# A change to a kernel

A Trainium2 kernel in Tile. Each change is traced through the code before it is run; then its result is given, and at the end why.

## The inputs

From the reference program:

~~~python
D_MODEL = 1024
BATCH = 1
SEQ = 512
DEPTH = 2
N_HEADS = 16
HEAD_DIM = D_MODEL // N_HEADS
Q_BLOCK = 128
POOL_WINDOWS = (2, 4, 8, 16)
N_POOL_GROUPS = len(POOL_WINDOWS)
POOL_CH = D_MODEL // N_POOL_GROUPS
N_EXPERTS = 32
N_EXPERT_GROUPS = 4
EXPERTS_PER_GROUP = N_EXPERTS // N_EXPERT_GROUPS
TOPK_GROUPS = 1
TOP_K = 2
D_FF_EXPERT = D_MODEL // 2
EXPERT_BLOCK = 256
N_MIXERS = 2
N_ATTN = (DEPTH + 1) // 2
N_POOL = DEPTH // 2
RMS_EPS = 1e-6
kernel_name = "fox_pool_interleaved_grouped_moe_adaln"
_drawn_inputs = setup_inputs
def setup_inputs(seed: int = 0) -> dict:
    key = jax.random.key(seed)
    ks = jax.random.split(key, 20)
    D, H, E, Fd = D_MODEL, N_HEADS, N_EXPERTS, D_FF_EXPERT
    nrm = lambda k, shape, s: jax.random.normal(k, shape, jnp.float32) * s
    return {
        "x": nrm(ks[0], (BATCH, SEQ, D), 1.0),
        "c": nrm(ks[1], (BATCH, D), 1.0),
        "norm_mix_g": 1.0 + nrm(ks[2], (DEPTH, D), 0.05),
        "norm_ffn_g": 1.0 + nrm(ks[3], (DEPTH, D), 0.05),
        "ada_w": nrm(ks[4], (DEPTH, D, 6 * D), 0.5 * D ** -0.5),
        "ada_b": nrm(ks[5], (DEPTH, 6 * D), 0.01),
        "attn_w_in": nrm(ks[6], (N_ATTN, D, 3 * D + H), D ** -0.5),
        "attn_f_bias": 2.0 + nrm(ks[7], (N_ATTN, H), 0.5),
        "attn_w_o": nrm(ks[8], (N_ATTN, D, D), D ** -0.5),
        "pool_w": nrm(ks[9], (N_POOL, N_POOL_GROUPS, POOL_CH, POOL_CH), POOL_CH ** -0.5),
        "pool_scale": 0.5 + nrm(ks[10], (N_POOL, D), 0.1),
        "router_w": nrm(ks[11], (D, E), D ** -0.5),
        "router_bias": nrm(ks[12], (E,), 0.01),
        "exp_w1": nrm(ks[13], (DEPTH, E, D, Fd), D ** -0.5),
        "exp_w3": nrm(ks[14], (DEPTH, E, D, Fd), D ** -0.5),
        "exp_w2": nrm(ks[15], (DEPTH, E, Fd, D), Fd ** -0.5),
        "norm_final_g": 1.0 + nrm(ks[16], (D,), 0.05),
    }
def setup_inputs(seed=0):
    import zlib
    import numpy as np
    out = dict(_drawn_inputs(seed))
    spreads = {}
    factors = {}
    for name, (base, spread) in spreads.items():
        noise = np.random.default_rng([zlib.crc32(name.encode()), seed]).standard_normal(out[name].shape)
        drawn = base * np.exp(spread * noise) if base else spread * noise
        out[name] = __import__('jax').numpy.asarray(drawn.astype(out[name].dtype))
    for name, factor in factors.items():
        out[name] = (out[name] * factor).astype(out[name].dtype)
    return out
~~~

## The kernel

This version passes the check below. Parts that the changes do not touch are left out, as marked.

~~~python
from contextlib import ExitStack
import concourse.bass as bass
import concourse.tile as tile
from concourse import mybir
from concourse.bass import ds
from concourse.masks import make_identity
from concourse._compat import with_exitstack
F32 = mybir.dt.float32
F32R = mybir.dt.float32r
BF16 = mybir.dt.bfloat16
I32 = mybir.dt.int32
AF = mybir.ActivationFunctionType
OP = mybir.AluOpType
AX = mybir.AxisListType
ENG = mybir.EngineType
PSUM = bass.MemoryType.PSUM
NEG = -3.0e38
EPS = 1e-6
D = 1024
T = 512
NT = 4
H = 16
NE = 32
NP = NE // 2
WINDOWS = (2, 4, 8, 16)
FRONT_SLOTS = 6
MORE_SLOTS = 6
W8 = 4
def raw(src, offset, ap):
    return bass.AP(tensor=src.tensor, offset=src.offset + offset, ap=ap)
class Stream:
    def __init__(self, nc):
        self.nc = nc
        self.pools = []
        self.free = []
        self.items = []
        self.next = 0
        self.live = {}
    def add_pool(self, pool, n):
        self.pools.append(pool)
        self.free.append(n)
    def add(self, key, src):
        self.items.append((key, src))
    def pump(self):
        while self.next < len(self.items) and any(self.free):
            i = next(i for i, n in enumerate(self.free) if n)
            key, src = self.items[self.next]
            self.next += 1
            self.free[i] -= 1
            t = self.pools[i].tile([128, 2048], F32, name="w", tag="w")
            n = 1
            for s in src.shape[1:]:
                n *= s
            dst = t[:, :n]
            if len(src.shape) == 3:
                dst = dst.rearrange("p (a b) -> p a b", b=src.shape[2])
            self.nc.sync.dma_start(dst, src)
            self.live[key] = (t, i)
    def get(self, key):
        return self.live[key][0]
    def done(self, *keys):
        for key in keys:
            self.free[self.live.pop(key)[1]] += 1
        self.pump()
# ... lines 65 to 71 left out
):
    nc = tc.nc
    V, S, PE, G = nc.vector, nc.scalar, nc.tensor, nc.gpsimd
    const = ctx.enter_context(tc.tile_pool(name="const", bufs=1))
    ring = ctx.enter_context(tc.tile_pool(name="ring", bufs=FRONT_SLOTS))
    psum = ctx.enter_context(tc.tile_pool(name="psum", bufs=2, space=PSUM))
    dram = ctx.enter_context(tc.tile_pool(name="dram", bufs=1, space=bass.MemoryType.DRAM))
    def bank(tag):
        return psum.tile([128, 512], F32, name=tag, tag=tag)
    xs = const.tile([128, NT, D], F32, name="xs")
    cc = const.tile([128, 8], F32, name="cc")
# ... lines 83 to 85 left out
    def ada_item(l, ch, j):
        stream.add(("ada", l, ch, j), ada_w[l, :, 2048 * ch:2048 * ch + 2048].rearrange(
            "(p j) n -> p j n", j=8)[:, j, :])
    def in_item(name, col):
        stream.add((name,), attn_w_in[0, :, col:col + 256].rearrange("(p j) n -> p j n", j=8))
    def expert_items(l, i):
        e0 = 2 * i
        for name, w in (("w1", exp_w1), ("w3", exp_w3)):
            for a in range(2):
                for ab in range(2):
                    stream.add((name, l, i, ab, a), w[l, e0 + ab].rearrange(
                        "(p j) f -> p (j f)", j=8)[:, 2048 * a:2048 * a + 2048])
        for a in range(2):
            for ab in range(2):
                stream.add(("w2", l, i, ab, a), exp_w2[l, e0 + ab].rearrange(
                    "(p j) d -> p (j d)", j=4)[:, 2048 * a:2048 * a + 2048])
# ... lines 102 to 109 left out
    for hf in range(2):
# ... lines 111 to 120 left out
    ident = const.tile([128, 128], F32, name="ident")
    make_identity(nc, ident)
    ones_f = const.tile([128, 128], F32, name="ones_f")
    V.memset(ones_f, 1.0)
    ones_b = const.tile([128, 128], BF16, name="ones_b")
    V.memset(ones_b, 1.0)
    tri_s = const.tile([128, 128], BF16, name="tri_s")
    G.affine_select(tri_s, ones_b, pattern=[[1, 128]], compare_op=OP.is_ge, fill=0.0, base=-1,
                    channel_multiplier=-1)
    iota = const.tile([128, 128], F32, name="iota")
    G.iota(iota, pattern=[[1, 128]], base=0, channel_multiplier=0, allow_small_or_imprecise_dtypes=True)
    w8 = const.tile([128, 8], F32, name="w8")
    G.iota(w8, pattern=[[-1, 8]], base=8, channel_multiplier=0, allow_small_or_imprecise_dtypes=True)
    rw = const.tile([128, 8, NE], F32, name="rw")
    nc.scalar.dma_start(rw, router_w.rearrange("(p j) e -> p j e", j=8))
    rbias = const.tile([128, NE], F32, name="rbias")
    nc.scalar.dma_start(rbias, raw(router_bias, 0, [[0, 128], [1, NE]]))
    eps = const.tile([128, 1], F32, name="eps")
    V.memset(eps, EPS)
    modT = [const.tile([128, 6, 8], F32, name=f"modT{l}") for l in range(2)]
    rstd = const.tile([128, NT], F32, name="rstd")
    ssq = const.tile([128, NT], F32, name="ssq")
    ada_ps = {}
    def ada_piece(l, ch, j):
        if j == 0:
            ada_ps[l] = bank("c")
        ps = ada_ps[l]
# ... lines 148 to 152 left out
        if j == 7:
            row = front.tile([128, 512], F32, name="row", tag="row")
# ... lines 155 to 171 left out
    def spread(l, v, halves, scratch):
        for h in range(2):
            dg = scratch()
            V.tensor_tensor(dg, ident[:, None, :].to_broadcast([128, 4, 128]),
                            modT[l][:, v, 4 * h:4 * h + 4, None].to_broadcast([128, 4, 128]), OP.mult)
            ps = bank("t")
            PE.matmul(ps, ones_f, dg.rearrange("p j n -> p (j n)"), start=True, stop=True)
            pv = ps.rearrange("p (j n) -> p n j", j=4)
            for n, dst in enumerate(halves):
                w = 128 // len(halves)
                dv = dst.rearrange("p (n j) -> p n j", j=8)[:, :, 4 * h:4 * h + 4]
                if n % 2 == 0:
                    S.copy(dv, pv[:, w * n:w * n + w, :])
                else:
                    V.tensor_copy(dv, pv[:, w * n:w * n + w, :])
    def rms(t, junk):
        S.activation(junk, xs[:, t, :], AF.Square, accum_out=ssq[:, t:t + 1])
        S.activation(rstd[:, t:t + 1], ssq[:, t:t + 1], AF.Sqrt, bias=eps, scale=1.0 / D)
        V.reciprocal(rstd[:, t:t + 1], rstd[:, t:t + 1])
    def turned(src, dst):
        for a in range(2):
            ps = bank("t")
            for j in range(4):
                PE.transpose(ps[:, 128 * j:128 * j + 128], src[:, 4 * a + j::8], ident)
            pv = ps.rearrange("p (j t) -> p j t", j=4)
            if a:
                V.tensor_copy(dst[:, 4:8, :], pv)
            else:
                S.copy(dst[:, 0:4, :], pv)
    fstack = ExitStack()
    front = fstack.enter_context(tc.tile_pool(name="front", bufs=1))
    crep = front.tile([128, 8, 32], F32, name="crep")
    adab = front.tile([128, 2, 6, 8], F32, name="adab")
    gains = front.tile([128, 2, 3, 8], F32, name="gains")
# ... lines 206 to 210 left out
    fb = front.tile([128, H], F32, name="fb")
    nc.scalar.dma_start(fb, raw(attn_f_bias, 0, [[0, 128], [1, H]]))
    wf = front.tile([128, 8, H], F32, name="wf")
    nc.scalar.dma_start(wf, attn_w_in[0, :, 3 * D:3 * D + H].rearrange("(p j) n -> p j n", j=8))
    tri_i = front.tile([128, 128], F32, name="tri_i")
    G.affine_select(tri_i, ones_f, pattern=[[1, 128]], compare_op=OP.is_ge, fill=0.0, base=0,
                    channel_multiplier=-1)
    cmask = front.tile([128, 128], F32, name="cmask")
# ... lines 219 to 221 left out
    def f4(shape):
        return front.tile([128] + shape, F32, name="f4", tag="f4", bufs=6)
    S.activation(cc, cc, AF.Silu)
    V.tensor_copy(crep, cc[:, :, None].to_broadcast([128, 8, 32]))
    raw_hT = front.tile([128, 8, T], F32, name="oT", tag="oT")
# ... lines 227 to 233 left out
    hThi = front.tile([128, 8, T], F32R, name="hThi", tag="hi")
    hTlo = front.tile([128, 8, T], F32R, name="hTlo", tag="lo")
# ... lines 236 to 240 left out
    fl = front.tile([128, NT, H], F32, name="fl")
    fa = front.tile([128, NT, H], F32, name="fa")
# ... lines 243 to 250 left out
    S.activation(fa, fa, AF.Exp, scale=-1.0)
    S.activation(fa, fa, AF.Ln, bias=1.0)
    V.scalar_tensor_tensor(fl, fl, 0.0, fa, op0=OP.min, op1=OP.subtract)
    Fq = front.tile([128, NT, H], F32, name="Fq")
# ... lines 255 to 263 left out
    FT = f4([T])[:H]
    S.activation(FT, psT[:H, :], AF.Copy, scale=-1.0)
    Fd = dram.tile([H, T], F32, name="Fd")
    nc.scalar.dma_start(Fd, FT)
    def split(shape, tag):
        hi = front.tile([128] + shape, F32R, name=tag + "h", tag="W8", bufs=W8)
        lo = front.tile([128] + shape, F32R, name=tag + "l", tag="W8", bufs=W8)
        return hi, lo
    def three(ps, lh, rh, first, last):
        (ah, al), (bh, bl) = lh, rh
        for n, (a, b) in enumerate(((ah, bh), (al, bh), (ah, bl))):
            PE.matmul(ps, a, b, start=first and n == 0, stop=last and n == 2)
    oT = front.tile([128, 8, T], F32, name="oT", tag="oT")
    QK = {}
    def project(hp):
        g2, hq = divmod(hp, 2)
        if hq == 0:
# ... lines 281 to 285 left out
            vs = front.tile([128, NT, 256], F32, name="vs", tag="vs", bufs=2)
# ... lines 287 to 296 left out
        hi, lo = split([2, 8, 128], "wqk")
# ... lines 298 to 303 left out
        for n, nm in enumerate("qk"):
# ... lines 305 to 307 left out
            ph = front.tile([128, T], F32R, name=nm + "h", tag=nm + "h", bufs=2)
            pl = front.tile([128, T], F32R, name=nm + "l", tag=nm + "l", bufs=2)
# ... lines 310 to 313 left out
    def attend(hp):
        vs = QK["v", hp // 2]
        hq = hp % 2
        (qh, ql), (kh, kl) = QK["q", hp], QK["k", hp]
# ... lines 318 to 320 left out
        for qt in range(NT):
# ... lines 322 to 332 left out
            mx = front.tile([128, 2], F32, name="mx", bufs=2)
            V.tensor_reduce(mx, sb[:, :, :n], AX.X, OP.max, negate=True)
            ls = front.tile([128, 2], F32, name="ls", bufs=2)
# ... lines 336 to 359 left out
    oThi = front.tile([128, 8, T], F32R, name="oThi", tag="hi")
    oTlo = front.tile([128, 8, T], F32R, name="oTlo", tag="lo")
# ... lines 362 to 366 left out
    for hf in range(2):
        wo = []
        for a in range(2):
            w = stream.get(("wo", hf, a)).rearrange("p (j n) -> p j n", j=4)
            hi, lo = split([4, 512], "wo")
            S.copy(hi, w)
            V.tensor_sub(lo, w, hi.bitcast(F32))
            stream.done(("wo", hf, a))
            wo.append((hi, lo))
        for t in range(NT):
            ps = bank("h")
            hs = slice(512 * hf, 512 * hf + 512)
            ts = slice(128 * t, 128 * t + 128)
            for j in range(8):
                hi, lo = wo[j // 4]
                three(ps, (oThi[:, j, ts], oTlo[:, j, ts]), (hi[:, j % 4, :], lo[:, j % 4, :]), j == 0, j == 7)
            tmp = f4([512])
            V.tensor_mul(tmp, ps, vecG[:, hs])
            G.tensor_add(xs[:, t, hs], xs[:, t, hs], tmp)
    fstack.close()
    if MORE_SLOTS:
        ring2 = ctx.enter_context(tc.tile_pool(name="ring2", bufs=MORE_SLOTS))
        stream.add_pool(ring2, MORE_SLOTS)
    mt = ctx.enter_context(tc.tile_pool(name="mt", bufs=1))
    stream.pump()
    def b4():
        return mt.tile([128, D], F32, name="b4", tag="b4", bufs=2)
    def u2(tag, bufs, shape, dt=F32):
        return mt.tile([128] + shape, dt, name=tag, tag=tag, bufs=bufs)
    def xgT():
        return mt.tile([128, 8, 128], F32, name="xgT", tag="xgT", bufs=2)
    rwA = mt.tile([128, 8, NE], F32, name="rwA")
    def route(l):
        gt = mt.tile([128, D], F32, name="gt", tag="gt")
        spread(l, 5, [gt], lambda: u2("s", 1, [4, 128]))
        A, sh = modT[l][:, 4, :], modT[l][:, 3, :]
        V.tensor_tensor(rwA, rw, A[:, :, None].to_broadcast([128, 8, NE]), OP.mult)
        shr = xgT()
        V.tensor_copy(shr, sh[:, :, None].to_broadcast([128, 8, 128]))
        psl = bank("c")
        for j in range(8):
            PE.matmul(psl[:, :NE], shr[:, j, :], rw[:, j, :], start=j == 0, stop=j == 7)
        cst = mt.tile([128, NE], F32, name="cst", tag="cst")
        V.tensor_copy(cst, psl[:, :NE])
        hi = mt.tile([128, NT, D], F32R, name="hi", tag="hi")
        lo = mt.tile([128, NT, D], F32R, name="lo", tag="lo")
        psl = bank("c")
        lg = mt.tile([128, NT, NE], F32, name="lg", tag="lg")
        for t in range(NT):
            rms(t, b4())
            xT = xgT()
            turned(xs[:, t, :], xT)
            S.activation(hi[:, t, :], xs[:, t, :], AF.Copy, scale=rstd[:, t:t + 1])
            V.scalar_tensor_tensor(lo[:, t, :], xs[:, t, :], rstd[:, t:t + 1], hi[:, t, :].bitcast(F32),
                                   op0=OP.mult, op1=OP.subtract)
            for j in range(8):
                PE.matmul(psl[:, NE * t:NE * t + NE], xT[:, j, :], rwA[:, j, :], start=j == 0, stop=j == 7)
            V.scalar_tensor_tensor(lg[:, t, :], psl[:, NE * t:NE * t + NE], rstd[:, t:t + 1], cst,
                                   op0=OP.mult, op1=OP.add)
        def sm(name, shape, dt=F32):
            return mt.tile(shape, dt, name=name, tag=name)
        sc = sm("sc", [128, NT, NE])
        se = sm("se", [128, 16, 8])
        e1 = sm("e1", [128, 16, 8])
        e2 = sm("e2", [128, 16, 8])
        m1 = sm("m1", [128, 16])
        m2 = sm("m2", [128, 16])
        mw = sm("mw", [128, 16])
        mg = sm("mg", [128, 4])
        S.activation(sc, lg, AF.Sigmoid)
        V.tensor_tensor(se.rearrange("p (t g) e -> p t (g e)", g=4), sc,
                        rbias[:, None, :].to_broadcast([128, NT, NE]), OP.add)
        w8b = w8[:, None, :].to_broadcast([128, 16, 8])
        def first_max(src, n, best, hot, wide, weight):
            V.tensor_reduce(best, src, AX.X, OP.max)
            bb = best[:, :, None].to_broadcast(wide)
            V.tensor_tensor(hot, src, bb, OP.is_equal)
            V.tensor_tensor(hot, hot, weight, OP.mult)
            mx = mw[:, :wide[1]]
            V.tensor_reduce(mx, hot, AX.X, OP.max)
            V.tensor_tensor(hot, hot, mx[:, :, None].to_broadcast(wide), OP.is_equal)
        first_max(se, 8, m1, e1, [128, 16, 8], w8b)
        V.scalar_tensor_tensor(se, e1, NEG, se, op0=OP.mult, op1=OP.add)
        first_max(se, 8, m2, e2, [128, 16, 8], w8b)
        V.tensor_add(e1, e1, e2)
        V.tensor_add(m1, m1, m2)
        m14 = m1.rearrange("p (t g) -> p t g", g=4)
        g4 = m2.rearrange("p (t g) -> p t g", g=4)
        first_max(m14, 4, mg, g4, [128, 4, 4], w8[:, None, :4].to_broadcast([128, 4, 4]))
        M = sm("M", [128, NT, NE], BF16)
        Mv = M.rearrange("p t (g e) -> p (t g) e", e=8)
        V.tensor_tensor(Mv, e1, m2[:, :, None].to_broadcast([128, 16, 8]), OP.mult)
        gate = sm("gate", [128, NT, NE])
        den = sm("den", [128, NT])
        V.tensor_tensor(gate, sc, M, OP.mult)
        V.tensor_reduce(den, gate, AX.X, OP.add)
        V.reciprocal(den, den)
        V.tensor_tensor(gate, gate, den[:, :, None].to_broadcast([128, NT, NE]), OP.mult)
        psr = bank("c")
        for t in range(NT):
            for u in range(t + 1):
                PE.matmul(psr[:, NE * t:NE * t + NE], tri_s if u == t else ones_b, M[:, u, :],
                          start=u == 0, stop=u == t)
        for u in range(NT):
            PE.matmul(psr[:, NE * NT:NE * NT + NE], ones_b, M[:, u, :], start=u == 0, stop=u == NT - 1)
        rank = sm("rank", [128, NT, NE])
        V.scalar_tensor_tensor(rank, psr[:, :NE * NT].rearrange("p (t e) -> p t e", e=NE), 1024.0, M,
                               op0=OP.add, op1=OP.mult)
        V.tensor_scalar(rank, rank, 1024.0, None, op0=OP.subtract)
        cnt = sm("cnt", [128, NP + 1])
        cnti = sm("cnti", [128, NP + 1], I32)
        V.tensor_reduce(cnt[:, :NP], psr[:, NE * NT:NE * NT + NE].rearrange("p (i a) -> p i a", a=2),
                        AX.X, OP.max)
        V.tensor_reduce(cnt[:, NP:], cnt[:, :NP], AX.X, OP.max)
        V.tensor_copy(cnti, cnt)
        return dict(l=l, gt=gt, hi=hi, lo=lo, gate=gate, rank=rank, cnt=cnti)
    def gather(R, rank, gate, io):
        P = u2("P", 1, [NT, 2, 64], F32R)
        wide = [128, NT, 2, 64]
        V.tensor_tensor(P, io[:, None, None, :].to_broadcast(wide), rank[:, :, :, None].to_broadcast(wide),
                        OP.is_equal)
        Pg = u2("Pg", 1, [NT, 2, 64])
        V.tensor_tensor(Pg, P.bitcast(F32), gate[:, :, :, None].to_broadcast(wide), OP.mult)
        pc = [bank("c"), bank("c")]
        for t in range(NT):
            lh = P[:, t].rearrange("p a s -> p (a s)")
            for part in ("hi", "lo"):
                for hf in range(2):
                    PE.matmul(pc[hf], lh, R[part][:, t, 512 * hf:512 * hf + 512],
                              start=t == 0 and part == "hi", stop=t == 3 and part == "lo")
        xg = b4().rearrange("s (j p) -> s j p", j=8)
        S.copy(xg[:, :, :64], pc[0].rearrange("s (p j) -> s j p", j=8))
        V.tensor_copy(xg[:, :, 64:], pc[1].rearrange("s (p j) -> s j p", j=8))
        return dict(P=P, Pg=Pg, xg=xg)
    def modulated(R, X):
        xT = xgT()
        A, sh = modT[R["l"]][:, 4, :], modT[R["l"]][:, 3, :]
        for a in range(2):
            ps = bank("t")
            for j in range(4):
                PE.transpose(ps[:, 128 * j:128 * j + 128], X["xg"][:, 4 * a + j, :], ident)
            for k in range(4):
                j = 4 * a + k
                src = ps[:, 128 * k:128 * k + 128]
                if a:
                    V.tensor_scalar(xT[:, j, :], src, A[:, j:j + 1], sh[:, j:j + 1], op0=OP.mult, op1=OP.add)
                else:
                    S.activation(xT[:, j, :], src, AF.Identity, scale=A[:, j:j + 1], bias=sh[:, j:j + 1])
        X["xT"] = xT
    def slots(X):
        P, Pg = X["P"], X["Pg"]
        pt = bank("t")
        for t in range(NT):
            PE.transpose(pt[:, 128 * t:128 * t + 128], P[:, t].rearrange("p a s -> p (a s)").bitcast(F32), ident)
        PT = u2("PT", 3, [NT, 128], F32R)
        S.copy(PT, pt.rearrange("s (t k) -> s t k", t=NT))
        pg = bank("t")
        for t in range(NT):
            PE.matmul(pg[:, 0:1], Pg[:, t].rearrange("p a s -> p (a s)"), ones_f[:, 0:1],
                      start=t == 0, stop=t == 3)
        gs = mt.tile([128, 1], F32, name="gs", tag="gs", bufs=4)
        V.tensor_copy(gs, pg[:, 0:1])
        X["PT"], X["gs"] = PT, gs
    def up(X, wt):
        p1, p3 = bank("h"), bank("h")
        for name, ps in (("w1", p1), ("w3", p3)):
            for j in range(8):
                for ab in range(2):
                    r = slice(64 * ab, 64 * ab + 64)
                    PE.matmul(ps[r, :], X["xT"][:, j, r], wt(name, ab, j), start=j == 0, stop=j == 7)
        s = mt.tile([128, 512], F32, name="s", tag="s")
        S.activation(s, p1, AF.Silu)
        g = u2("g", 2, [4, 128])
        V.tensor_tensor(g, s.rearrange("s (p j) -> s j p", j=4), p3.rearrange("s (p j) -> s j p", j=4), OP.mult)
        X["g"] = g
    def turn(X):
        ps = bank("t")
        for j in range(4):
            PE.transpose(ps[:, 128 * j:128 * j + 128], X["g"][:, j, :], ident)
        gT = u2("gT", 2, [4, 128])
        V.tensor_copy(gT, ps.rearrange("p (j t) -> p j t", j=4))
        X["gT"] = gT
    def down(R, X, wt):
        yh = mt.tile([128, D], F32R, name="yh", tag="yh")
        yl = mt.tile([128, D], F32R, name="yl", tag="yl")
        for hf in range(2):
            hs = slice(512 * hf, 512 * hf + 512)
            py = bank("y")
            for j in range(4):
                for ab in range(2):
                    r = slice(64 * ab, 64 * ab + 64)
                    PE.matmul(py[r, :], X["gT"][:, j, r], wt("w2", ab, j)[:, hs], start=j == 0, stop=j == 3)
            y = u2("y", 1, [512])
            V.scalar_tensor_tensor(y, py, X["gs"], R["gt"][:, hs], op0=OP.mult, op1=OP.mult)
            S.copy(yh[:, hs], y)
            V.tensor_sub(yl[:, hs], y, yh[:, hs].bitcast(F32))
        X["y"] = (yh, yl)
    def combine(X):
        yh, yl = X["y"]
        for hf in range(2):
            for t in range(NT):
                hs = slice(512 * hf, 512 * hf + 512)
                ps = bank("c")
                PE.matmul(ps, X["PT"][:, t, :], yh[:, hs], start=True, stop=False)
                PE.matmul(ps, X["PT"][:, t, :], yl[:, hs], start=False, stop=True)
                V.tensor_add(xs[:, t, hs], xs[:, t, hs], ps)
    BUSY = [ENG.PE, ENG.DVE, ENG.Activation]
    def experts(R):
        l = R["l"]
        def wt(i):
            def get(name, ab, j):
                if name == "w2":
                    return stream.get((name, l, i, ab, j // 2))[:, 1024 * (j % 2):1024 * (j % 2) + 1024]
                return stream.get((name, l, i, ab, j // 4))[:, 512 * (j % 4):512 * (j % 4) + 512]
            return get
        def sl(a, i):
            return a[:, :, 2 * i:2 * i + 2]
        def pick(i):
            return gather(R, sl(R["rank"], i), sl(R["gate"], i), iota[:, :64])
        def prepare(Z):
            modulated(R, Z)
            slots(Z)
        X = pick(0)
        prepare(X)
        for i in range(NP):
            up(X, wt(i))
            v = nc.values_load(R["cnt"][0:1, i:i + 1], min_val=0, max_val=T, engines=BUSY)
            with tc.If(v > 64):
                Z = gather(R, sl(R["rank"], i), sl(R["gate"], i), iota[:, 64:])
                prepare(Z)
                up(Z, wt(i))
                turn(Z)
            stream.done(*[(n, l, i, ab, a) for n in ("w1", "w3") for a in range(2) for ab in range(2)])
            last = i + 1 == NP
            Xn = None if last else pick(i + 1)
            turn(X)
            if not last:
                modulated(R, Xn)
            down(R, X, wt(i))
            if not last:
                slots(Xn)
            combine(X)
            with tc.If(v > 64):
                down(R, Z, wt(i))
                combine(Z)
            stream.done(*[("w2", l, i, ab, a) for a in range(2) for ab in range(2)])
            X = Xn
        top = nc.values_load(R["cnt"][0:1, NP:NP + 1], min_val=0, max_val=T,
                             engines=BUSY + [ENG.Pool, ENG.SP])
        with tc.If(top > 128):
            with tc.For_i(0, NP, 1) as p:
                v = nc.values_load(R["cnt"][0:1, ds(p, 1)], min_val=0, max_val=T, engines=BUSY + [ENG.Pool, ENG.SP])
                with tc.If(v > 128):
                    rk = mt.tile([128, NT, 2], F32, name="rk", tag="rk")
                    gk = mt.tile([128, NT, 2], F32, name="gk", tag="gk")
                    V.tensor_scalar(rk, R["rank"][:, :, ds(p * 2, 2)], 128.0, None, op0=OP.subtract)
                    V.tensor_copy(gk, R["gate"][:, :, ds(p * 2, 2)])
                    with tc.For_i(0, 6, 1):
                        def fetch(name, ab, j):
                            if name == "w2":
                                w = mt.tile([128, 1024], F32, name="b4", tag="b4", bufs=2)
                                src = exp_w2[l, ds(p * 2 + ab, 1)].rearrange(
                                    "o (p j) d -> p (o j) d", j=4)[:, j, :]
                                G.dma_start(w, src)
                                return w
                            w = mt.tile([128, 1024], F32, name="b4", tag="b4", bufs=2)
                            src = (exp_w1 if name == "w1" else exp_w3)[l, ds(p * 2 + ab, 1)].rearrange(
                                "o (p j) f -> p (o j) f", j=8)[:, j, :]
                            G.dma_start(w[:, :512], src)
                            return w[:, :512]
                        Z = gather(R, rk, gk, iota[:, :64])
                        prepare(Z)
                        up(Z, fetch)
                        turn(Z)
                        down(R, Z, fetch)
                        combine(Z)
                        V.tensor_scalar(rk, rk, 64.0, None, op0=OP.subtract)
    experts(route(0))
    Bm = [u2("PT", 3, [4, 128]), u2("PT", 3, [4, 128])]
    Bs = u2("PT", 3, [4, 128])
    den1 = mt.tile([128, 128], F32, name="den1", tag="den1")
    for g, win in enumerate(WINDOWS):
        b = Bm[0][:, g, :]
        G.affine_select(b, ones_f, pattern=[[1, 128]], compare_op=OP.is_ge, fill=0.0, base=0,
                        channel_multiplier=-1)
        G.affine_select(b, b, pattern=[[-1, 128]], compare_op=OP.is_ge, fill=0.0, base=win - 1,
                        channel_multiplier=1)
        V.tensor_scalar(den1, iota, 1.0, float(win), op0=OP.add, op1=OP.min)
        V.reciprocal(den1, den1)
        V.tensor_mul(Bm[1][:, g, :], b, den1)
        V.scalar_tensor_tensor(b, b, 1.0 / win, ident, op0=OP.mult, op1=OP.subtract)
        V.tensor_sub(Bm[1][:, g, :], Bm[1][:, g, :], ident)
        V.memset(Bs[:, g, :], 1.0 / win)
        G.affine_select(Bs[:, g, :], Bs[:, g, :], pattern=[[-1, 128]], compare_op=OP.is_ge, fill=0.0,
                        base=win - 1 - 128, channel_multiplier=1)
    A = [u2("g", 2, [512]) for _ in range(2)]
    sh = [u2("gT", 2, [512]) for _ in range(2)]
    gm = mt.tile([128, D], F32, name="gt", tag="gt")
    for v, dst in ((1, A), (0, sh), (2, [gm])):
        spread(1, v, dst, lambda: u2("s", 1, [4, 128]))
    pw = stream.get(("pw",))
    prev = None
    for t in range(NT):
        tag = ("yh", "yl")[t % 2]
        h = mt.tile([128, D], F32, name=tag, tag=tag)
        tmp = b4()
        rms(t, tmp)
        for k in range(2):
            ks = slice(512 * k, 512 * k + 512)
            V.scalar_tensor_tensor(h[:, ks], xs[:, t, ks], rstd[:, t:t + 1], A[k], op0=OP.mult, op1=OP.mult)
            V.tensor_add(h[:, ks], h[:, ks], sh[k])
        pT = xgT()
        for a in range(2):
            ps = bank("t")
            for k in range(4):
                cidx = 4 * a + k
                g = cidx // 2
                cs = slice(128 * cidx, 128 * cidx + 128)
                PE.matmul(ps[:, 128 * k:128 * k + 128], h[:, cs], Bm[1 if t == 0 else 0][:, g, :],
                          start=True, stop=t == 0)
                if t:
                    PE.matmul(ps[:, 128 * k:128 * k + 128], prev[96:128, cs], Bs[96:128, g, :],
                              start=False, stop=True)
            pv = ps.rearrange("p (j t) -> p j t", j=4)
            if a:
                V.tensor_copy(pT[:, 4:8, :], pv)
            else:
                S.copy(pT[:, 0:4, :], pv)
        for hf in range(2):
            ps = bank("h")
            hs = slice(512 * hf, 512 * hf + 512)
            for g in range(2):
                for k in range(2):
                    gi = 2 * hf + g
                    PE.matmul(ps[:, 256 * g:256 * g + 256], pT[:, 2 * gi + k, :],
                              pw[:, 512 * gi + 256 * k:512 * gi + 256 * k + 256], start=k == 0, stop=k == 1)
            V.tensor_mul(tmp[:, hs], ps, gm[:, hs])
            V.tensor_add(xs[:, t, hs], xs[:, t, hs], tmp[:, hs])
        prev = h
    stream.done(("pw",))
    experts(route(1))
    fg = xgT().rearrange("p j t -> p (j t)")
    G.dma_start(fg, raw(norm_final_g, 0, [[0, 128], [1, D]]))
    for t in range(NT):
        o = b4()
        rms(t, o)
        V.scalar_tensor_tensor(o, xs[:, t, :], rstd[:, t:t + 1], fg, op0=OP.mult, op1=OP.mult)
        nc.sync.dma_start(out[0, 128 * t:128 * t + 128, :], o)
_INS = ['x', 'c', 'norm_mix_g', 'norm_ffn_g', 'ada_w', 'ada_b', 'attn_w_in', 'attn_f_bias', 'attn_w_o',
        'pool_w', 'pool_scale', 'router_w', 'router_bias', 'exp_w1', 'exp_w3', 'exp_w2', 'norm_final_g']
def kernel(**inputs):
    import numpy as np
    import concourse.bacc as bacc
    from concourse.bass_utils import run_bass_kernel_spmd
    nc = bacc.Bacc("TRN2", target_bir_lowering=False, num_devices=1)
    arrays, args = {}, []
    for name in _INS:
        a = np.ascontiguousarray(inputs[name])
        arrays[f"in_{name}_dram"] = a
        args.append(nc.dram_tensor(f"in_{name}_dram", a.shape, mybir.dt.from_np(a.dtype),
                                   kind="ExternalInput").ap())
    args.append(nc.dram_tensor("out_0_dram", (1, T, D), F32, kind="ExternalOutput").ap())
    with tile.TileContext(nc) as tc:
        kernel_body(tc, *args)
    r = run_bass_kernel_spmd(nc, [arrays], core_ids=[0])
    return r.results[0]["out_0_dram"]
~~~

## The check

Each version is built for the chip and then run in the instruction-level simulator with its race detector on. The run must end, and the outputs must be finite and agree with the reference within bounds. A version can fail by a data race, a semaphore race, a deadlock, NaN or inf, wrong values, a read of memory that it has not written, or a refusal by the build. The simulator fills memory that was never written with NaN and refuses most reads of bytes that still belong to an earlier tile. Tile gives a tile its slot at its first write; tiles of one tag take their slots in the order in which the code first writes them, while other ready work may be reordered; a deadlock over slots is found when the kernel is built.

## Change 1, to the kernel above

~~~diff
--- before.py
+++ after.py
@@ -24,7 +24,7 @@
 NP = NE // 2
 WINDOWS = (2, 4, 8, 16)
 FRONT_SLOTS = 6
-MORE_SLOTS = 6
+MORE_SLOTS = 7
 W8 = 4
 def raw(src, offset, ap):
     return bass.AP(tensor=src.tensor, offset=src.offset + offset, ap=ap)
@@ -389,8 +389,6 @@
         stream.add_pool(ring2, MORE_SLOTS)
     mt = ctx.enter_context(tc.tile_pool(name="mt", bufs=1))
     stream.pump()
-    def b4():
-        return mt.tile([128, D], F32, name="b4", tag="b4", bufs=2)
     def u2(tag, bufs, shape, dt=F32):
         return mt.tile([128] + shape, dt, name=tag, tag=tag, bufs=bufs)
     def xgT():
@@ -408,16 +406,17 @@
             PE.matmul(psl[:, :NE], shr[:, j, :], rw[:, j, :], start=j == 0, stop=j == 7)
         cst = mt.tile([128, NE], F32, name="cst", tag="cst")
         V.tensor_copy(cst, psl[:, :NE])
-        hi = mt.tile([128, NT, D], F32R, name="hi", tag="hi")
-        lo = mt.tile([128, NT, D], F32R, name="lo", tag="lo")
+        hi = mt.tile([128, NT, 8, 128], F32R, name="hi", tag="hi")
+        lo = mt.tile([128, NT, 8, 128], F32R, name="lo", tag="lo")
         psl = bank("c")
         lg = mt.tile([128, NT, NE], F32, name="lg", tag="lg")
         for t in range(NT):
-            rms(t, b4())
+            rms(t, u2("y", 1, [D], BF16))
             xT = xgT()
             turned(xs[:, t, :], xT)
-            S.activation(hi[:, t, :], xs[:, t, :], AF.Copy, scale=rstd[:, t:t + 1])
-            V.scalar_tensor_tensor(lo[:, t, :], xs[:, t, :], rstd[:, t:t + 1], hi[:, t, :].bitcast(F32),
+            xv = xs[:, t, :].rearrange("s (p j) -> s j p", j=8)
+            S.activation(hi[:, t], xv, AF.Copy, scale=rstd[:, t:t + 1])
+            V.scalar_tensor_tensor(lo[:, t], xv, rstd[:, t:t + 1], hi[:, t].bitcast(F32),
                                    op0=OP.mult, op1=OP.subtract)
             for j in range(8):
                 PE.matmul(psl[:, NE * t:NE * t + NE], xT[:, j, :], rwA[:, j, :], start=j == 0, stop=j == 7)
@@ -462,6 +461,9 @@
         V.tensor_reduce(den, gate, AX.X, OP.add)
         V.reciprocal(den, den)
         V.tensor_tensor(gate, gate, den[:, :, None].to_broadcast([128, NT, NE]), OP.mult)
+        ghl = sm("ghl", [128, NT, NE, 2], F32R)
+        V.tensor_copy(ghl[:, :, :, 0], gate)
+        V.tensor_sub(ghl[:, :, :, 1], gate, ghl[:, :, :, 0].bitcast(F32))
         psr = bank("c")
         for t in range(NT):
             for u in range(t + 1):
@@ -473,60 +475,110 @@
         V.scalar_tensor_tensor(rank, psr[:, :NE * NT].rearrange("p (t e) -> p t e", e=NE), 1024.0, M,
                                op0=OP.add, op1=OP.mult)
         V.tensor_scalar(rank, rank, 1024.0, None, op0=OP.subtract)
-        cnt = sm("cnt", [128, NP + 1])
-        cnti = sm("cnti", [128, NP + 1], I32)
-        V.tensor_reduce(cnt[:, :NP], psr[:, NE * NT:NE * NT + NE].rearrange("p (i a) -> p i a", a=2),
-                        AX.X, OP.max)
-        V.tensor_reduce(cnt[:, NP:], cnt[:, :NP], AX.X, OP.max)
+        cnt = sm("cnt", [128, NE + NP + 1])
+        cnti = sm("cnti", [128, NE + NP + 1], I32)
+        V.tensor_copy(cnt[:, :NE], psr[:, NE * NT:NE * NT + NE])
+        V.tensor_reduce(cnt[:, NE:NE + NP], cnt[:, :NE].rearrange("p (i a) -> p i a", a=2), AX.X, OP.max)
+        V.tensor_reduce(cnt[:, NE + NP:], cnt[:, :NE], AX.X, OP.max)
         V.tensor_copy(cnti, cnt)
-        return dict(l=l, gt=gt, hi=hi, lo=lo, gate=gate, rank=rank, cnt=cnti)
-    def gather(R, rank, gate, io):
+        return dict(l=l, gt=gt, hi=hi, lo=lo, ghl=ghl, rank=rank, cnt=cnti)
+    def shifted(R, ps, xT, j):
+        A, sh = modT[R["l"]][:, 4, j:j + 1], modT[R["l"]][:, 3, j:j + 1]
+        if j % 2:
+            V.tensor_scalar(xT[:, j, :], ps, A, sh, op0=OP.mult, op1=OP.add)
+        else:
+            S.activation(xT[:, j, :], ps, AF.Identity, scale=A, bias=sh)
+    def gather(R, rank, ghl, io):
         P = u2("P", 1, [NT, 2, 64], F32R)
         wide = [128, NT, 2, 64]
         V.tensor_tensor(P, io[:, None, None, :].to_broadcast(wide), rank[:, :, :, None].to_broadcast(wide),
                         OP.is_equal)
-        Pg = u2("Pg", 1, [NT, 2, 64])
-        V.tensor_tensor(Pg, P.bitcast(F32), gate[:, :, :, None].to_broadcast(wide), OP.mult)
-        pc = [bank("c"), bank("c")]
-        for t in range(NT):
-            lh = P[:, t].rearrange("p a s -> p (a s)")
-            for part in ("hi", "lo"):
-                for hf in range(2):
-                    PE.matmul(pc[hf], lh, R[part][:, t, 512 * hf:512 * hf + 512],
-                              start=t == 0 and part == "hi", stop=t == 3 and part == "lo")
-        xg = b4().rearrange("s (j p) -> s j p", j=8)
-        S.copy(xg[:, :, :64], pc[0].rearrange("s (p j) -> s j p", j=8))
-        V.tensor_copy(xg[:, :, 64:], pc[1].rearrange("s (p j) -> s j p", j=8))
-        return dict(P=P, Pg=Pg, xg=xg)
-    def modulated(R, X):
+        P = P.rearrange("p t a s -> p t (a s)")
         xT = xgT()
-        A, sh = modT[R["l"]][:, 4, :], modT[R["l"]][:, 3, :]
         for a in range(2):
-            ps = bank("t")
-            for j in range(4):
-                PE.transpose(ps[:, 128 * j:128 * j + 128], X["xg"][:, 4 * a + j, :], ident)
+            ps = bank("c")
             for k in range(4):
-                j = 4 * a + k
-                src = ps[:, 128 * k:128 * k + 128]
-                if a:
-                    V.tensor_scalar(xT[:, j, :], src, A[:, j:j + 1], sh[:, j:j + 1], op0=OP.mult, op1=OP.add)
-                else:
-                    S.activation(xT[:, j, :], src, AF.Identity, scale=A[:, j:j + 1], bias=sh[:, j:j + 1])
-        X["xT"] = xT
+                pk = ps[:, 128 * k:128 * k + 128]
+                for t in range(NT):
+                    PE.matmul(pk, R["hi"][:, t, 4 * a + k, :], P[:, t], start=t == 0, stop=False)
+                    PE.matmul(pk, R["lo"][:, t, 4 * a + k, :], P[:, t], start=False, stop=t == 3)
+                shifted(R, pk, xT, 4 * a + k)
+        return dict(P=P, xT=xT, ghl=ghl)
     def slots(X):
-        P, Pg = X["P"], X["Pg"]
+        P = X["P"]
         pt = bank("t")
         for t in range(NT):
-            PE.transpose(pt[:, 128 * t:128 * t + 128], P[:, t].rearrange("p a s -> p (a s)").bitcast(F32), ident)
-        PT = u2("PT", 3, [NT, 128], F32R)
+            PE.transpose(pt[:, 128 * t:128 * t + 128], P[:, t].bitcast(F32), ident)
+        PT = u2("PT", 4, [NT, 128], F32R)
         S.copy(PT, pt.rearrange("s (t k) -> s t k", t=NT))
         pg = bank("t")
+        n = X["ghl"].shape[2]
         for t in range(NT):
-            PE.matmul(pg[:, 0:1], Pg[:, t].rearrange("p a s -> p (a s)"), ones_f[:, 0:1],
-                      start=t == 0, stop=t == 3)
+            PE.matmul(pg[:, :n], P[:, t], X["ghl"][:, t, :], start=t == 0, stop=t == 3)
         gs = mt.tile([128, 1], F32, name="gs", tag="gs", bufs=4)
-        V.tensor_copy(gs, pg[:, 0:1])
+        if n == 2:
+            V.tensor_reduce(gs, pg[:, :2], AX.X, OP.add)
+        else:
+            V.tensor_reduce(gs[:64], pg[:64, :2], AX.X, OP.add)
+            V.tensor_reduce(gs[64:], pg[64:, 2:4], AX.X, OP.add)
         X["PT"], X["gs"] = PT, gs
+    def gather1(R, rank, ghl):
+        P = u2("P", 1, [NT, 2, 64], F32R)
+        wide = [128, NT, 2, 64]
+        V.tensor_tensor(P, iota[:, None, None, 64:].to_broadcast(wide),
+                        rank[:, :, None, None].to_broadcast(wide), OP.is_equal)
+        P = P.rearrange("p t a s -> p t (a s)")
+        xT = xgT()[:, :, :64]
+        ps = bank("c")
+        for j in range(8):
+            pk = ps[:, 64 * j:64 * j + 64]
+            for t in range(NT):
+                PE.matmul(pk, R["hi"][:, t, j, :], P[:, t, :64], start=t == 0, stop=False)
+                PE.matmul(pk, R["lo"][:, t, j, :], P[:, t, :64], start=False, stop=t == 3)
+            shifted(R, pk, xT, j)
+        return dict(P=P, xT=xT, ghl=ghl)
+    def up1(X, wt, ab):
+        ps = bank("h")
+        for n, name in enumerate(("w1", "w3")):
+            for j in range(8):
+                w = wt(name, ab, j).rearrange("p (f q) -> p f q", q=4)
+                for qh in range(2):
+                    PE.matmul(ps[64 * qh:64 * qh + 64, 256 * n:256 * n + 256], X["xT"][:, j, :],
+                              w[:, :, 2 * qh:2 * qh + 2], start=j == 0, stop=j == 7)
+        s = u2("s", 1, [256])
+        S.activation(s, ps[:, :256], AF.Silu)
+        g = u2("g", 2, [2, 128])
+        V.tensor_tensor(g, s.rearrange("s (p q) -> s q p", q=2),
+                        ps[:, 256:].rearrange("s (p q) -> s q p", q=2), OP.mult)
+        pt = bank("t")
+        for q in range(2):
+            PE.transpose(pt[:, 128 * q:128 * q + 128], g[:, q, :], ident)
+        gT = mt.tile([128, 2, 2, 64], F32, name="gTz", tag="gTz", bufs=2)
+        V.tensor_copy(gT, pt[:, :256].rearrange("p (q h s) -> p h q s", q=2, h=2))
+        X["gT"] = gT.rearrange("p h q s -> p (h q) s")
+    def down1(R, X, wt, ab):
+        yh = mt.tile([128, 512], F32R, name="yh", tag="yh")
+        yl = mt.tile([128, 512], F32R, name="yl", tag="yl")
+        py = bank("y")
+        for j in range(4):
+            for hf in range(2):
+                PE.matmul(py[64 * hf:64 * hf + 64, :], X["gT"][:, j, :],
+                          wt("w2", ab, j)[:, 512 * hf:512 * hf + 512], start=j == 0, stop=j == 3)
+        y = u2("y", 1, [512])
+        for hf in range(2):
+            r = slice(64 * hf, 64 * hf + 64)
+            V.scalar_tensor_tensor(y[r, :], py[r, :], X["gs"][r, :], R["gt"][r, 512 * hf:512 * hf + 512],
+                                   op0=OP.mult, op1=OP.mult)
+        S.copy(yh, y)
+        V.tensor_sub(yl, y, yh.bitcast(F32))
+        for hf in range(2):
+            r = slice(64 * hf, 64 * hf + 64)
+            hs = slice(512 * hf, 512 * hf + 512)
+            for t in range(NT):
+                ps = bank("c")
+                PE.matmul(ps, X["PT"][r, t, :], yh[r, :], start=True, stop=False)
+                PE.matmul(ps, X["PT"][r, t, :], yl[r, :], start=False, stop=True)
+                V.tensor_add(xs[:, t, hs], xs[:, t, hs], ps)
     def up(X, wt):
         p1, p3 = bank("h"), bank("h")
         for name, ps in (("w1", p1), ("w3", p3)):
@@ -579,71 +631,72 @@
                     return stream.get((name, l, i, ab, j // 2))[:, 1024 * (j % 2):1024 * (j % 2) + 1024]
                 return stream.get((name, l, i, ab, j // 4))[:, 512 * (j % 4):512 * (j % 4) + 512]
             return get
-        def sl(a, i):
-            return a[:, :, 2 * i:2 * i + 2]
+        ghl4 = R["ghl"].rearrange("p t e k -> p t (e k)")
         def pick(i):
-            return gather(R, sl(R["rank"], i), sl(R["gate"], i), iota[:, :64])
-        def prepare(Z):
-            modulated(R, Z)
-            slots(Z)
+            return gather(R, R["rank"][:, :, 2 * i:2 * i + 2], ghl4[:, :, 4 * i:4 * i + 4], iota[:, :64])
+        def count(k):
+            return nc.values_load(R["cnt"][0:1, k:k + 1], min_val=0, max_val=T, engines=BUSY)
         X = pick(0)
-        prepare(X)
+        slots(X)
         for i in range(NP):
             up(X, wt(i))
-            v = nc.values_load(R["cnt"][0:1, i:i + 1], min_val=0, max_val=T, engines=BUSY)
+            Z = [None, None]
+            v = count(NE + i)
             with tc.If(v > 64):
-                Z = gather(R, sl(R["rank"], i), sl(R["gate"], i), iota[:, 64:])
-                prepare(Z)
-                up(Z, wt(i))
-                turn(Z)
+                for ab in range(2):
+                    e = 2 * i + ab
+                    u = count(e)
+                    with tc.If(u > 64):
+                        Z[ab] = gather1(R, R["rank"][:, :, e], R["ghl"][:, :, e, :])
+                        slots(Z[ab])
+                        up1(Z[ab], wt(i), ab)
             stream.done(*[(n, l, i, ab, a) for n in ("w1", "w3") for a in range(2) for ab in range(2)])
             last = i + 1 == NP
             Xn = None if last else pick(i + 1)
             turn(X)
-            if not last:
-                modulated(R, Xn)
             down(R, X, wt(i))
             if not last:
                 slots(Xn)
             combine(X)
             with tc.If(v > 64):
-                down(R, Z, wt(i))
-                combine(Z)
+                for ab in range(2):
+                    u = count(2 * i + ab)
+                    with tc.If(u > 64):
+                        down1(R, Z[ab], wt(i), ab)
             stream.done(*[("w2", l, i, ab, a) for a in range(2) for ab in range(2)])
             X = Xn
-        top = nc.values_load(R["cnt"][0:1, NP:NP + 1], min_val=0, max_val=T,
+        top = nc.values_load(R["cnt"][0:1, NE + NP:NE + NP + 1], min_val=0, max_val=T,
                              engines=BUSY + [ENG.Pool, ENG.SP])
         with tc.If(top > 128):
             with tc.For_i(0, NP, 1) as p:
-                v = nc.values_load(R["cnt"][0:1, ds(p, 1)], min_val=0, max_val=T, engines=BUSY + [ENG.Pool, ENG.SP])
+                v = nc.values_load(R["cnt"][0:1, ds(p + NE, 1)], min_val=0, max_val=T, engines=BUSY + [ENG.Pool, ENG.SP])
                 with tc.If(v > 128):
                     rk = mt.tile([128, NT, 2], F32, name="rk", tag="rk")
-                    gk = mt.tile([128, NT, 2], F32, name="gk", tag="gk")
+                    gk = mt.tile([128, NT, 4], F32R, name="gk", tag="gk")
                     V.tensor_scalar(rk, R["rank"][:, :, ds(p * 2, 2)], 128.0, None, op0=OP.subtract)
-                    V.tensor_copy(gk, R["gate"][:, :, ds(p * 2, 2)])
+                    V.tensor_copy(gk, ghl4[:, :, ds(p * 4, 4)].bitcast(F32))
                     with tc.For_i(0, 6, 1):
                         def fetch(name, ab, j):
+                            w = xgT().rearrange("p j t -> p (j t)")
                             if name == "w2":
-                                w = mt.tile([128, 1024], F32, name="b4", tag="b4", bufs=2)
                                 src = exp_w2[l, ds(p * 2 + ab, 1)].rearrange(
                                     "o (p j) d -> p (o j) d", j=4)[:, j, :]
                                 G.dma_start(w, src)
                                 return w
-                            w = mt.tile([128, 1024], F32, name="b4", tag="b4", bufs=2)
                             src = (exp_w1 if name == "w1" else exp_w3)[l, ds(p * 2 + ab, 1)].rearrange(
                                 "o (p j) f -> p (o j) f", j=8)[:, j, :]
                             G.dma_start(w[:, :512], src)
                             return w[:, :512]
                         Z = gather(R, rk, gk, iota[:, :64])
-                        prepare(Z)
+                        slots(Z)
                         up(Z, fetch)
                         turn(Z)
                         down(R, Z, fetch)
                         combine(Z)
                         V.tensor_scalar(rk, rk, 64.0, None, op0=OP.subtract)
     experts(route(0))
-    Bm = [u2("PT", 3, [4, 128]), u2("PT", 3, [4, 128])]
-    Bs = u2("PT", 3, [4, 128])
+    Bm = [u2("PT", 4, [4, 128]), u2("PT", 4, [4, 128])]
+    Bs = u2("PT", 4, [4, 128])
     den1 = mt.tile([128, 128], F32, name="den1", tag="den1")
     for g, win in enumerate(WINDOWS):
         b = Bm[0][:, g, :]
@@ -669,8 +722,7 @@
     for t in range(NT):
         tag = ("yh", "yl")[t % 2]
         h = mt.tile([128, D], F32, name=tag, tag=tag)
-        tmp = b4()
-        rms(t, tmp)
+        rms(t, u2("y", 1, [D], BF16))
         for k in range(2):
             ks = slice(512 * k, 512 * k + 512)
             V.scalar_tensor_tensor(h[:, ks], xs[:, t, ks], rstd[:, t:t + 1], A[k], op0=OP.mult, op1=OP.mult)
@@ -700,15 +752,17 @@
                     gi = 2 * hf + g
                     PE.matmul(ps[:, 256 * g:256 * g + 256], pT[:, 2 * gi + k, :],
                               pw[:, 512 * gi + 256 * k:512 * gi + 256 * k + 256], start=k == 0, stop=k == 1)
-            V.tensor_mul(tmp[:, hs], ps, gm[:, hs])
-            V.tensor_add(xs[:, t, hs], xs[:, t, hs], tmp[:, hs])
+            tmp = u2("P", 1, [512])
+            V.tensor_mul(tmp, ps, gm[:, hs])
+            V.tensor_add(xs[:, t, hs], xs[:, t, hs], tmp)
         prev = h
     stream.done(("pw",))
     experts(route(1))
     fg = xgT().rearrange("p j t -> p (j t)")
     G.dma_start(fg, raw(norm_final_g, 0, [[0, 128], [1, D]]))
+    os = mt.tile([128, NT, D], F32, name="os", tag="hi")
     for t in range(NT):
-        o = b4()
+        o = os[:, t, :]
         rms(t, o)
         V.scalar_tensor_tensor(o, xs[:, t, :], rstd[:, t:t + 1], fg, op0=OP.mult, op1=OP.mult)
         nc.sync.dma_start(out[0, 128 * t:128 * t + 128, :], o)
~~~

### Trace

1. The diff, hunk by hunk.
- `MORE_SLOTS` 6 to 7: `ring2` gains one `[128, 2048]` F32 slot.
- `b4` removed; `rms` junk becomes a BF16 `[D]` tile of tag `y`.
- `hi`/`lo` become `[NT, 8, 128]`, written from the view `s (p j) -> s j p`.
- New `ghl` (F32R, gate split hi/lo); `cnt` grows to 49 columns.
- `shifted` new; `gather` multiplies `hi`/`lo` by `P` into bank `c`; `Pg` and `modulated` removed.
- `slots`: `PT` bufs 4, the gate matmul uses `P` and `ghl` into bank `t`.
- New `gather1`, `up1`, `down1` (banks `c`, `h`, `t`, `y`; tag `gTz`).
- `experts`: nested `tc.If` per expert; `fetch` tiles move to tag `xgT`.
- `Bm`/`Bs` bufs 4; `tmp` on tag `P`; `os` on tag `hi`.

2. Space, as a difference per partition. Added: ring slot 8192, `PT` slot 2048, `ghl` 1024, `gTz` 2×1024, `cnt`/`cnti` about 256, `gk` 32, in total about 13600 bytes. Removed: `b4` 2×4096, `Pg` 2048, in total 10240. Net growth is about 3.3 KiB. `y` stays 2048 bytes (1024 BF16), `os` equals `hi` at 16384. The full total is not added up here, so the sum stays open.

3. Layout of `gather`. `hi[:, t, j, p]` holds feature `8p + j` of the token. `PE.matmul(pk, R["hi"][:, t, 4 * a + k, :], P[:, t])` gives partition p, column slot, which equals the old transposed `xg`. `shifted` scales by `modT[..][:, 4, j:j + 1]`, the same index as `modulated` used. For a=0 the columns are 0, 128, 256, 384 with j=0..3; for a=1, j=4..7. The layout agrees with `w1` rows `(p j)`.

4. Do the groups in one bank clear each other? Group k starts at `start=t == 0` on `hi` and ends at `stop=t == 3` on `lo` before group k+1 is issued. Matmuls complete in program order, and a start clears bits, not data. `shifted` reads `pk` on ScalarE or VectorE while the next group targets the same bank; all go through the one tile `ps`, whose same-bank accesses Tile orders across engines. Closed.

5. `cnt` columns. 0..31 come from `tensor_copy`, 32..47 from the pair maximum, 48 from the overall maximum. `count(NE + i)` reads 32..47, `count(e)` 0..31, `top` reads 48. All are written before `V.tensor_copy(cnti, cnt)`.

6. `slots`. For a pair `n` = 4: `pg[:, :4]` holds, per slot row, hi and lo of both experts' gates; rows 0..63 sum columns 0:2, rows 64..127 columns 2:4. For `gather1`, `n` = 2 and both halves of `P` are equal, so `gs` is duplicated, as `down1` needs. The reads cover only written columns.

7. `up1` and `down1` values. Group (n, qh) writes partitions `64*qh` onward, columns `256*n` onward. qh=0 and qh=1 lie in different quadrants, and n=0 ends before n=1 starts. `g[:, q, f]` holds feature `4f + 2qh + q`; `gT` index `(h q)` = 2h+q = j, matching `w2` rows `(p j)` with j=4. In `down1`, `y[r]`, `py[r]`, `gs[r]`, `gt[r]` start on the same partition. The hf=0 matmuls use rows 0..63 and hf=1 rows 64..127, different row tiles, each into a fresh `bank("c")` tile that a `tensor_add` reads before reuse. F32R outputs there cover all 128 partitions. No fault in the values.

8. Slots across the nested Ifs. Live at the worst point of trip i: `PT` of X, Z[0], Z[1], Xn = 4 of 4; `gs` 4 of 4; `gTz` 2 of 2. `xgT`: `X["xT"]` is released after `up`, so `gather1` has room. `P` (1 slot) is released by `slots` before the next `gather`. `g` and `s` are consumed inside `up1` while X's `g` holds the other `g` slot. `Z[ab]` is written and read under the same test `u > 64` on unchanged `cnt`. The old code carried tiles between two sibling Ifs; here they cross two levels. The Trainium skill does not say how that is handled, so this remains an open risk.

9. The overflow loop: can `fetch` share tag `xgT`, `bufs=2`, with `xT`? In the body, `gather` writes `xT` into slot A. `up(Z, fetch)` calls `wt(name, ab, j)` 32 times; each tile is written by `G.dma_start` and read by exactly one matmul, `PE.matmul(ps[r, :], X["xT"][:, j, r], wt(name, ab, j), ...)`. Fetch 1 takes slot B; its matmul needs `xT`, already complete. Fetch 2 waits for B, freed by matmul 1. Fetch 32 follows the same way, and A is freed after matmul 32. One free slot is enough. Might fetch 1 and 2 take both slots before `xT`? Tiles of one tag are first written in code order, and `xT` comes first. `down` calls `wt("w2", ab, j)` 16 times, again one read each, with both slots free. No cycle forms. Outside the loop no `xgT` tile is live: the last X has finished `up`, and `fg` comes later.

10. Operand legality of the new instructions.
- `V.tensor_copy(ghl[:, :, :, 0], gate)` writes F32R at step 2, 4-byte aligned; `gk` is F32R written from an F32 view, so VectorE does the rounding.
- Gate matmul: both operands F32R, output 2 or 4 columns from partition 0.
- `gather1`: F32R moving operand of 64 columns, 128 output partitions.
- `up1`: moving operand `[128, 128, 2]`, 256 elements, within the 512 limit, F32 on both sides.
- `V.tensor_tensor(g, ...)` has one PSUM input.
- `rms` writes BF16 junk with an F32 `accum_out=ssq[:, t:t + 1]`; the accumulator adds fp32 results per the Trainium skill's page "ScalarE activation tables: per-element evaluation and per-set limits". The destination of the sum is F32, so a low-precision refusal is unlikely, though possible.

11. Remaining hunks. `tmp` on tag `P` is written whole by `tensor_mul` before the add. `Bm`, `Bs` take 3 of 4 `PT` slots. `os[:, t, :]` is written by `rms`, overwritten by the scale, then stored; each t uses its own 4096 bytes, and the slot is free once layer 1's `hi` has been read for the last time. The removed `b4` and `Pg` carried no ordering that another tile relied on.

12. Weighing. No step reaches a certain fault. Open risks in order of meeting: SBUF space at +3.3 KiB, a build refusal of the narrow F32R matmul or the nested Ifs, then a slot deadlock. The riskiest new access is `w = xgT().rearrange("p j t -> p (j t)")` beside the live `xT`, closed by `bufs=2` in `xgT` and the single read of each fetched tile in `up`. The forecast is a pass, with moderate confidence.

Verdict before the run: it passes the check (chance of passing: 58 in 100).

### Result

The version deadlocked.

~~~text
DeadlockException: Deadlock detected!
Tile w_3754 (needed by I-3755, InstDMACopy from kernel.py::57) is waiting for a slot of tag 'w' (without tag= or offset=, a tile's tag is its name) of pool 'ring' (bufs=6); all of that tag's slots are held by w_2789, w_2795, w_2851, w_2857, w_2975, w_2981.
Tile w_3766 (needed by I-3767, InstDMACopy from kernel.py::57) is waiting for a slot of tag 'w' (without tag= or offset=, a tile's tag is its name) of pool 'ring2' (bufs=7); all of that tag's slots are held by w_3102, w_3104, w_3106, w_3108, w_3110, w_3112, w_3114.
Tile g_3602 (needed by I-3463, BassTileConditionalBlock from kernel.py::645) is waiting for a slot of tag 'g' (without tag= or offset=, a tile's tag is its name) of pool 'mt' (bufs=2); only 1 of that tag's slots is held (by g_3449), but this control-flow block can't start until as many are free as its body uses.
If the tiles on a line above must be live at the same time, raise bufs= for their tag or give some of them another tag.
  line 783, in kernel: with tile.TileContext(nc) as tc:
~~~

## Trying a fix

The block I-3463 (line 645, `with tc.If(v > 64):`) cannot start: tag `g` has 2 slots, g_3449 holds one, and g_3602 is the first tile that the body needs. g_3449 is X's `g`, written by `up(X, wt(i))` and read only by `turn(X)` after the block. The body calls `up1` twice, and each call makes `g = u2("g", 2, [2, 128])`. Two slots are asked for and one is free; the old body made one. Step 8 counted reuse inside the body, but the block claims its slots before starting. The `w` lines follow: w_3754 and w_3766 wait for weights that the blocked body must still read. A repair can supply two slots free at that point. Tag `gT` has them: the previous `down` has finished with it and `turn(X)` comes later. It costs no space, unlike a third `g`.

~~~diff
--- before.py
+++ after.py
@@ -548,5 +548,5 @@
         s = u2("s", 1, [256])
         S.activation(s, ps[:, :256], AF.Silu)
-        g = u2("g", 2, [2, 128])
+        g = u2("gT", 2, [2, 128])
         V.tensor_tensor(g, s.rearrange("s (p q) -> s q p", q=2),
                         ps[:, 256:].rearrange("s (p q) -> s q p", q=2), OP.mult)
~~~

The block then needs no `g` slot, and both `gT` slots are free when it starts, so X's `g` may stay live across it. `turn(X)` takes `gT` only after the block. The tile of 1024 bytes fits a slot of 2048, so space is unchanged. Other tags in the body hold: X leaves three `PT` and three `gs` slots, and `gTz` has two. Hidden risks remain: registers in nested Ifs, and the new F32R shapes. Chance of passing: 69 in 100.

The patched version passed the check.

The build and run confirm that `up1`'s tile on tag `gT` removes the shortage. The patch cures the fault for the check; the patched version was not run on a chip. "g_3602 is the first tile that the body needs" is false: `gather1` writes `P` first. Nor are all the held weights ones that the body must read: the `w2` tiles are read only after the block.

## Why change 1 failed

The deciding rule comes from the message: a control-flow block whose tiles hold none of a tag's slots yet cannot start until as many slots of that tag are free as its body uses, capped at `bufs`. Here 2 − 1 = 1 slot was free, and the tile that held the other had its reader, `turn(X)`, behind the block. Before the change X's `g` crossed this If as well, but the body took one `g` tile, in `up(Z, wt(i))`, and one slot was free.

On a chip. The build stops while the instructions are being ordered, so no program exists and nothing reaches a chip.

The trace in hindsight. Step 8 went wrong: "`g` and `s` are consumed inside `up1` while X's `g` holds the other `g` slot." It assumed, unchecked, that the second `up1` could reuse the slot that the first released. The printed code showed the danger: `for ab in range(2)` inside the If raises the body's `g` tiles from one to two, while `turn(X)` comes only after the block.

The remark on `xgT` in that step holds because `X["xT"]` is released before the block, which frees both slots. Step 12's "No step reaches a certain fault" rests on that miss; the slot deadlock it listed last is what the build reported. The nested Ifs, the narrow F32R matmul and `fetch` on `xgT` all stand in the patched version, which passes. The sums of step 2 (13600, 10240) and the counts of step 9 (32, 16) recount correctly.

To carry over. When a change adds `tile()` calls inside a `tc.If` body, count, per tag none of whose earlier tiles the body uses, the tiles the whole body allocates, Python loops and nested Ifs included but capped at `bufs`, against the slots left free by tiles written before the block and still read after it. The cap matters: the body writes two `P` tiles on one slot, and the patched version still builds. Peak liveness inside the body is not the test.
